# A change to a kernel

A Trainium2 kernel in raw Bass. Each change is traced through the code before it is run; then its result is given, and at the end why.

## The inputs

From the reference program:

~~~python
D_MODEL = 1024
BATCH = 1
SEQ = 512
DEPTH = 2
N_META = 16
Q_BLOCK = 128
GROUP_HEAD_DIM = 64
D_MIX = D_MODEL
ATTN_HEADS = 8
ATTN_HEAD_DIM = 64
D_ATTN = ATTN_HEADS * ATTN_HEAD_DIM
D_CONV = D_MIX // 4
D_SC = D_MIX - D_ATTN - D_CONV
CONV_KERNEL = 31
SC_KERNEL = 3
D_FF = 2816
FFN_KERNEL = 3
RMS_EPS = 1e-6
LN_EPS = 1e-5
IN_SPLITS = (D_ATTN, D_ATTN, D_ATTN, ATTN_HEADS,
             D_CONV, D_CONV,
             D_SC, D_SC, D_SC)
D_IN = sum(IN_SPLITS)
NEG_INF = -1e30
HEAD_DIM = 64
N_HEADS = D_MODEL // HEAD_DIM
N_MIXERS = 4
GROUP_HEADS = N_HEADS // N_MIXERS
GROUP_WIDTH = GROUP_HEADS * HEAD_DIM
D_FF_2 = 4 * D_MODEL
NORM_EPS = 1e-6
NEG_INF_2 = -1e30
FORCE = 1e30
TINY = 1e-30
N_BUCKETS = 32
MAX_DISTANCE = 128
N_BIAS_HEADS = 3 * GROUP_HEADS
MOBA_BLOCK = 256
MOBA_TOPK = 3
MOBA_Q_CHUNK = 64
NSA_KV_DIM = HEAD_DIM
CMP_LEN = 32
CMP_STRIDE = 16
CMP_HIDDEN = 256
SLC_LEN = 64
SLC_TOPN = 4
WINDOW = 512
DIFF_HALF = HEAD_DIM // 2
D_IN_2 = sum(SPLIT_SIZES)
def setup_inputs(seed=0):
    out = dict(first_inputs(seed))
    for name, value in second_inputs(seed + 1).items():
        if name != "x":
            out[name + "_2"] = value
    return out
def setup_inputs(seed=0):
    import zlib
    import numpy as np
    out = dict(_drawn_inputs(seed))
    spreads = {}
    factors = {'a_ln_b': 3.727,
     'norm_attn_2': 2.803,
     'cmp_pos_k_2': 8.0,
     'cmp_pos_v_2': 6.96,
     'cmp_k_w1_2': 3.24,
     'cmp_k_w2_2': 3.237,
     'diff_lambda_2': 8.0,
     'diff_subln_2': 4.67}
    for name, (base, spread) in spreads.items():
        noise = np.random.default_rng([zlib.crc32(name.encode()), seed]).standard_normal(out[name].shape)
        drawn = base * np.exp(spread * noise) if base else spread * noise
        out[name] = jnp.asarray(drawn.astype(out[name].dtype))
    for name, factor in factors.items():
        out[name] = (out[name] * factor).astype(out[name].dtype)
    return out
~~~

## The kernel

This version passes the check below. Parts that the changes do not touch are left out, as marked.

~~~python
from contextlib import ExitStack, nullcontext
from dataclasses import dataclass
from typing import Callable
import numpy as np
import concourse.bass as bass
from concourse import mybir
F32 = mybir.dt.float32
F32R = mybir.dt.float32r
ALU = mybir.AluOpType
ACT = mybir.ActivationFunctionType
AX_X = mybir.AxisListType.X
P = 128
# ... lines 13 to 15 left out
SEQ, META = 512, 16
# ... lines 17 to 19 left out
DH = 64
# ... lines 21 to 27 left out
TB = SEQ
# ... lines 29 to 39 left out
    def __init__(self, sem, per_layer, step=1):
        self.sem, self.per_layer, self.step = sem, per_layer, step
    def at(self, layer, n):
        return layer * (self.per_layer * self.step) + n * self.step
# ... lines 44 to 53 left out
class Scope:
    def __init__(self, nc, ctx):
        self.nc, self.ctx = nc, ctx
    def sb(self, name, shape, dtype=F32):
        return self.ctx.enter_context(self.nc.sbuf_tensor(name, shape, dtype))
# ... lines 59 to 90 left out
        mm = nc.tensor.matmul(out[c], a_lo, b_hi, start=False, stop=stop)
# ... lines 92 to 103 left out
    ps, mm_done, free, w_lo = S["psum"], W["mm_done"], S["psum_free"], W["w_lo"]
# ... lines 105 to 229 left out
    ps, mm_done, free, w_lo = S["psum"], W["mm_done"], S[L.free], W["w_lo"]
# ... lines 231 to 287 left out
    ps, mm_done, free = S["psum"], W["mm_done"], S[L.free]
# ... lines 289 to 309 left out
    ps, mm_done, free = S["psum"], W["mm_done"], S[L.free]
# ... lines 311 to 424 left out
    for c, (c0, cn) in enumerate(chunks(TA)):
        mm = nc.tensor.matmul(S["psum"][:, 6 + c, 0:cn], S["mean_mat"][:, :], y[:, k, c0:c0 + cn],
                              start=(k == 0), stop=(k == KD - 1))
# ... lines 428 to 464 left out
def fox_stage(nc, S, layer, M):
    ps, ident = S["psum"], S["ident"]
# ... lines 467 to 472 left out
    prob, junk, top, top_turned, top_rows = (M[x] for x in ("prob", "junk", "top", "top_turned", "top_rows"))
    f_cols, sums = M["f_cols"], M["sums"]
    meta_q, meta_n, meta_top, meta_sum, meta_p, meta_pt = (
        M[x] for x in ("meta_q", "meta_n", "meta_top", "meta_sum", "meta_p", "meta_pt"))
    scored, maxed, joined, split_top, turned, rows_out = (
        S[x] for x in ("fx_scored", "fx_maxed", "fx_joined", "fx_split_top", "fx_turned", "fx_rows_out"))
    score_t, probs, mixed, copied, logged, inverted, scaled = (
# ... lines 480 to 482 left out
    PAIRS, K = HEADS_A // 2, FOX_STEPS
# ... lines 484 to 488 left out
    def key_tile(jj):
        j = K - 1 - jj
        c0 = max(0, P * j - META)
# ... lines 492 to 496 left out
    with nc.Block() as block:
        @block.tensor
        def _(pe):
            def score(pair, u):
                i, a, b = FOX_UNITS[u]
                back = 2 if pair == 0 else 1
                if u >= back or pair:
                    pe.wait_ge(maxed.sem, maxed.at(layer, K * pair + u - back + 1))
                if u == 0 and pair:
                    pe.wait_ge(rows_out.sem, rows_out.at(layer, pair))
                pass_waits(pe, S)
                out = [ps[:, score_bank(pair, u, h), 0:b - a] for h in range(2)]
                q = [q_cols((qk_hi, qk_lo), pair, h, META + P * i, P) for h in range(2)]
                k = [k_cols((qk_hi, qk_lo), pair, h, a, b - a) for h in range(2)]
                for n, (x, z) in enumerate(((0, 0), (0, 1), (1, 0))):
                    for h in range(2):
                        nc.tensor.matmul(out[h], q[h][x], k[h][z], start=(n == 0), stop=False)
                for h in range(2):
                    rows = slice(DH * h, DH * (h + 1))
                    mm = nc.tensor.matmul(out[h], pick_f[rows, pair, :], f_rows[rows, a:b], start=False, stop=True)
                mm.then_inc(scored.sem, 1)
# ... lines 518 to 522 left out
            def transposed(pair, jj):
                j, kn, c0, n = key_tile(jj)
# ... lines 525 to 541 left out
                for h in range(2):
                    rows = slice(DH * h, DH * (h + 1))
                    mm = nc.tensor.matmul(out[h], pick_m[rows, :], top_rows[rows, c0:SEQ], start=False, stop=True,
                                          skip_group_check=True)
                mm.then_inc(score_t.sem, 1)
            def mix(pair, jj):
                j, kn, c0, n = key_tile(jj)
                g = K * pair + jj
                pe.wait_ge(probs.sem, probs.at(layer, g + 1))
                if jj == 0 and pair:
                    pe.wait_ge(copied.sem, copied.at(layer, pair))
                    pe.wait_ge(logged.sem, logged.at(layer, 2 * pair))
                pass_waits(pe, S)
                for h in range(2):
                    mm = nc.tensor.matmul(ps[:, 6 + h, c0:SEQ], v[0:kn, j, pair, DH * h:DH * h + P],
                                          prob[0:kn, g % SLOTS, h, 0:n], start=(jj == 0), stop=(jj == K - 1),
                                          skip_group_check=True)
                mm.then_inc(mixed.sem, 1)
# ... lines 560 to 602 left out
        def _(act):
            def exponent(pair, jj):
                j, kn, c0, n = key_tile(jj)
# ... lines 606 to 613 left out
            def log_sums(pair):
# ... lines 615 to 617 left out
                for h in range(2):
                    rows, other = slice(DH * h, DH * (h + 1)), slice(DH * (1 - h), DH * (2 - h))
# ... lines 620 to 643 left out
        def _(dve):
            def maxima(pair, u):
                i, a, b = FOX_UNITS[u]
                n = b - a
                dve.wait_ge(scored.sem, scored.at(layer, K * pair + u + 1))
                if pair or u >= 2:
                    dve.wait_ge(maxed.sem, maxed.at(layer, K * pair + u - 1))
                if u == 0 and pair:
                    dve.wait_ge(split_top.sem, split_top.at(layer, 2 * pair))
                pass_waits(dve, S)
                masks = strip[:, 0:n] if (a, b) == (0, 264) else strip[:, TA - n:TA]
                for h in range(2):
                    last = nc.vector.tensor_tensor_reduce(
                        junk[:, (K * pair + u) % 2, h, 0:n], ps[:, score_bank(pair, u, h), 0:n], masks, 1.0, -3e38, ALU.add, ALU.max,
                        top[:, h, FOX_MAX[u]:FOX_MAX[u] + 1])
                last.then_inc(maxed.sem, 1)
                if u == 1:
                    dve.wait_ge(maxed.sem, maxed.at(layer, K * pair + 2))
                    nc.vector.tensor_tensor(top[:, :, 3:4], top[:, :, 3:4], top[:, :, 4:5], ALU.max).then_inc(joined.sem, 1)
# ... lines 663 to 674 left out
            def rows_of_maxima(pair):
                dve.wait_ge(turned.sem, turned.at(layer, pair + 1))
                nc.vector.tensor_copy(top_rows[:, :], ps[:, 0, :]).then_inc(rows_out.sem, 1)
            def copy_mixed(pair):
                dve.wait_ge(mixed.sem, mixed.at(layer, K * (pair + 1)))
                for h in range(2):
                    rows = slice(DH * h, DH * (h + 1))
                    last = nc.vector.tensor_copy(y[rows, pair, META:TA], ps[rows, 6 + h, :])
                last.then_inc(copied.sem, 1)
# ... lines 684 to 746 left out
def start_stage(nc, G, S, A, ctx, h, fixed, strip, strip_meta, ones):
    ps, ring, rstd = G["psum"], G["ring"], G["rstd"]
    consts = G["consts"]
    def sem(name):
        return ctx.enter_context(nc.semaphore(name))
    loaded, tables_in, consts_in, masks_in = (sem(x) for x in ("loaded", "tables_in", "consts_in_a", "masks_in_a"))
    x_in = [sem(f"x_in{q}") for q in range(4)]
    one_row, multiplied, copied = (sem("bias_" + x) for x in ("one_row", "multiplied", "copied"))
# ... lines 755 to 830 left out
    ps, mm_done, w_lo = S["psum"], W["mm_done"], W["w_lo"]
# ... lines 832 to 1123 left out
    ps, y, sq = S["psum"], M["y"], S["scratch"]
# ... lines 1125 to 1167 left out
    ps, mm_done, w_lo = S["psum"], W["mm_done"], W["w_lo"]
# ... lines 1169 to 1278 left out
def first_stack(nc, G, A, h):
    with ExitStack() as ctx:
        sb = Scope(nc, ctx).sb
        def sem(name):
            return ctx.enter_context(nc.semaphore(name))
        def signal(name, per_layer, step=1):
# ... lines 1285 to 1289 left out
        def part(where, at, *shape):
# ... lines 1291 to 1295 left out
        M = {"col": col, "cols": cols[:, :], "steps": STEPS_A, "strip": strip, "strip_meta": strip_meta, "fixed": fixed}
# ... lines 1297 to 1355 left out
                M["top_turned"], M["top_rows"] = local.sb("fox_top_turned", [P, 4, P], F32R), local.sb("fox_top_rows", [P, SEQ], F32R)
# ... lines 1357 to 1395 left out
F_MB, F_DF, F_NSQ, F_KSW, F_TILES = 0, 4, 8, 10, 11
# ... lines 1397 to 1402 left out
CMP_PAD = 32
# ... lines 1404 to 1413 left out
UNITS_B = (
# ... lines 1415 to 1421 left out
STEPS_B, HALF_ROW = 4, 48
# ... lines 1423 to 1438 left out
def project_stage_b(nc, S, G, W, layer, A, M, h):
    ps, mm_done, w_lo = S["psum"], W["mm_done"], W["w_lo"]
# ... lines 1441 to 1450 left out
    with nc.Block() as block:
# ... lines 1452 to 1507 left out
        def _(act):
# ... lines 1509 to 1529 left out
            for p in range(FM):
# ... lines 1531 to 1534 left out
                nc.scalar.activation(out, ps[:, p % 4, :], ACT.Copy, scale=scale).then_inc(high_out.sem, 1)
# ... lines 1536 to 1593 left out
STICK_UNITS = [(it, st) for it in range(2) for st in (3, 2, 1, 0)]
def stick_stage(nc, S, ring, layer, A, M):
    ps, w, mm_done, plain, v, col, y = S["psum"], ring["tiles"], ring["mm_done"], M["plain"], M["v"], M["col"], M["y"]
    ident_r, mask_r = M["fix"]("ident"), M["fix"]("mask_sb")
    z_in, bounded, logged, softplus, logit, weight, mixed, stored = (
# ... lines 1599 to 1603 left out
    base, mm_base, U = 12, 50, len(STICK_UNITS)
# ... lines 1605 to 1610 left out
    with nc.Block() as block:
# ... lines 1612 to 1616 left out
        def _(pe):
            def compress(kv, s):
# ... lines 1619 to 1621 left out
                for l8 in range(8):
                    for m in range(2):
                        cols = slice((2 * l8 + m) * UNIT, (2 * l8 + m + 1) * UNIT)
                        at = CMP_PAD * (2 * kv + m)
                        mm = nc.tensor.matmul(ps[:, 7, at:at + N_CMP], w[:, s, cols], xb[:, kv, 8 * s + l8, :],
                                              start=(kv == 0 and s == 0 and l8 == 0 and m == 0), stop=(s == 1 and l8 == 7),
                                              skip_group_check=True)
# ... lines 1629 to 1639 left out
            def logits(g):
# ... lines 1641 to 1644 left out
                for hh in range(2):
# ... lines 1646 to 1650 left out
                    mm = nc.tensor.matmul(out, M["tri"][:, :], term(st)[:, hh, :], start=False, stop=True,
                                          skip_group_check=True)
                mm.then_inc(logit.sem, 1)
            def mix(g):
                it, st = STICK_UNITS[g]
                pe.wait_ge(weight.sem, weight.at(layer, g + 1))
                if g == 4:
                    pe.wait_ge(stored.sem, stored.at(layer, 1))
                pass_waits(pe, S)
                for hh in range(2):
                    rows = slice(DH * hh, DH * (hh + 1))
                    at = V_SB + DH * (2 * it + hh)
                    mm = nc.tensor.matmul(ps[rows, 6, P * st:TB], v[:, st, at:at + DH], aw[:, g % 2, hh, 0:width(g)],
                                          start=(st == 3), stop=(st == 0), skip_group_check=True)
                mm.then_inc(mixed.sem, 1)
# ... lines 1666 to 1688 left out
        def _(act):
            def log_term(g):
                buf = ln[:, g % 2, :, 0:width(g)]
                act.wait_ge(bounded.sem, bounded.at(layer, g + 1))
                nc.scalar.activation(buf, buf, ACT.Exp).then_inc(logged.sem, 1)
                act.wait_ge(logged.sem, logged.at(layer, 2 * g + 1))
                nc.scalar.activation(buf, buf, ACT.Ln, bias=1.0).then_inc(logged.sem, 1)
            def weights(g):
                if g >= 2:
                    act.wait_ge(mixed.sem, mixed.at(layer, g - 1))
                act.wait_ge(logit.sem, logit.at(layer, g + 1))
                nc.scalar.activation(aw[:, g % 2, :, 0:width(g)], pair(g), ACT.Exp).then_inc(weight.sem, 1)
            load_ln_and_exp(nc, act)
            act.wait_ge(lam_step.sem, lam_step.at(layer, 1))
            nc.scalar.activation(M["lam"][:, 0:2], M["lam"][:, 0:2], ACT.Exp).then_inc(lam_step.sem, 1)
            gates = M["gates"][:, :, :]
            nc.scalar.activation(gates, v[:, :, V_G:V_G + 12], ACT.Exp, scale=-1.0).then_inc(lam_step.sem, 1)
            act.wait_ge(lam_step.sem, lam_step.at(layer, 3))
            nc.scalar.activation(gates, gates, ACT.Ln, bias=1.0).then_inc(lam_step.sem, 1)
            act.wait_ge(lam_step.sem, lam_step.at(layer, 4))
            nc.scalar.activation(gates, gates, ACT.Exp, scale=-1.0).then_inc(lam_step.sem, 1)
# ... lines 1710 to 1722 left out
        def _(dve):
            lam, pr, lv = M["lam"], M["lam_products"], col("lambda")
# ... lines 1725 to 1737 left out
            def softplus_of(g):
                it, st = STICK_UNITS[g]
                n = width(g)
                dve.wait_ge(logged.sem, logged.at(layer, 2 * (g + 1)))
# ... lines 1742 to 1761 left out
            for g in range(1, U):
# ... lines 1763 to 1765 left out
                if g == 5:
                    dve.wait_ge(mixed.sem, mixed.at(layer, 4))
# ... lines 1768 to 1803 left out
            nc.vector.scalar_tensor_tensor(out=M["neg_lam"][:, :], in0=lam[:, 1:2], scalar=lam[:, 0:1],
                                           in1=col("neg_lambda_init"), op0=ALU.subtract, op1=ALU.add)
            dve.wait_ge(projected.sem, projected.at(layer, 1))
            dve.wait_ge(cmp_placed.sem, cmp_placed.at(layer, 1))
            nc.vector.tensor_tensor(M["k_cmp"][1][:, 0:N_CMP + 1], ps[:, 7, 128:128 + N_CMP + 1],
                                    M["k_cmp"][0][:, 0:N_CMP + 1].bitcast(F32), ALU.subtract)
# ... lines 1810 to 1812 left out
            dve.wait_ge(mixed.sem, mixed.at(layer, U))
            nc.vector.tensor_copy(y[:, Y_SB + 1, :], ps[:, 6, :])
def attend_stage_b(nc, S, layer, M):
    ps, ident, fix = S["psum"], S["ident"], M["fix"]
    fm, crossed, v, y, strips = M["fm"], M["crossed"], M["v"], M["y"], M["strips"]
    prob, junk, top, top_turned, top_rows, sums, part_y, gate = (
        M[x] for x in ("prob", "junk", "top", "top_turned", "top_rows", "sums", "part_y", "gate"))
    cn, cmax, csum, pc, k_cmp, v_cmp = (M[x] for x in ("cn", "cmax", "csum", "pc", "k_cmp", "v_cmp"))
    imp, gt, eq, rank = (M[x] for x in ("imp", "gt", "eq", "rank"))
    scored, maxed, joined, split_top, turned, rows_out = (
        S["at_" + x] for x in ("scored", "maxed", "joined", "split_top", "turned", "rows_out"))
    score_t, biased, probs, mixed, copied, logged, inverted, pooled = (
        S["at_" + x] for x in ("score_t", "biased", "probs", "mixed", "copied", "logged", "inverted", "pooled"))
    side_pe, side_act, side_dve, cleared = S["side_pe"], S["side_act"], S["side_dve"], S["at_cleared"]
    gate_pe, gate_out = S["gate_pe"], S["gate_out"]
# ... lines 1828 to 1833 stand in the diff
    def q_cols(u, h, at, n):
        return [x[rows(u, h), u["q"], at:at + n] for x in fm]
    def k_cols(u, h, at, n):
        if u["k"] in ("win", "slc"):
            own = (u["k"] == "slc") == (h == 0)
            return [f[rows(u, h), F_KSW, at:at + n] if own else c[rows(u, h), at:at + n] for f, c in zip(fm, crossed)]
# ... lines 1840 to 1846 left out
    PRODUCTS = ((0, 0), (0, 1), (1, 0))
    with nc.Block() as block:
        @block.tensor
        def _(pe):
            def score(n, step):
                u, i = UNITS_B[n], K - 1 - step
                w = P * (i + 1)
# ... lines 1854 to 1861 stand in the diff
                q = [q_cols(u, h, P * i, P) for h in range(2)]
                k = [k_cols(u, h, 0, w) for h in range(2)]
                for m, (a, b) in enumerate(PRODUCTS):
                    for h in range(2):
                        mm = nc.tensor.matmul(ps[:, bank + h, 0:w], q[h][a], k[h][b], start=(m == 0),
                                              stop=(m == 2 and "selected" not in u))
                if "selected" in u:
                    for h in range(2):
                        at = slice(DH * h + 32, DH * (h + 1))
                        mm = nc.tensor.matmul(ps[:, bank + h, 0:w], top_rows[at, P * i:P * (i + 1)], fix("pick_sel")[at, 0:w],
                                              start=False, stop=True)
                mm.then_inc(scored.sem, 1)
            def turn_top(n):
                pe.wait_ge(split_top.sem, split_top.at(layer, 2 * n + 2))
# ... lines 1876 to 1884 stand in the diff
                    for i in range(4):
                        mm = nc.tensor.transpose(ps[:, 1, P * i:P * (i + 1)], cn[:, P * i:P * (i + 1)], ident[:, :])
                elif n in (1, 2):
                    pe.wait_ge(side_act.sem, side_act.at(layer, 3))
                    mm = nc.tensor.matmul(ps[:, 1, :], v_cmp[:, n - 1, :], pc[:, :], start=True, stop=True)
                elif n == 3:
                    for i in range(4):
                        mm = nc.tensor.matmul(ps[:, 1, N_SLC * i:N_SLC * (i + 1)], pc[:, P * i:P * (i + 1)], M["cover"][:, :],
                                              start=True, stop=True)
# ... lines 1894 to 1901 stand in the diff
                    pe.wait_ge(side_act.sem, side_act.at(layer, 3))
                elif n in (1, 2):
                    pe.wait_ge(side_dve.sem, side_dve.at(layer, D_MIX + n))
                elif n == 3:
                    pe.wait_ge(side_dve.sem, side_dve.at(layer, D_SEL + 1))
                elif n == 7:
                    pe.wait_ge(side_act.sem, side_act.at(layer, 5))
            def transposed(n, step):
                u, j = UNITS_B[n], K - 1 - step
                g, c0 = K * n + step, P * j
# ... lines 1912 to 1918 stand in the diff
                pass_waits(pe, S)
                out = [ps[:, turned_bank(g) + h, 0:w] for h in range(2)]
                k = [k_cols(u, h, c0, P) for h in range(2)]
                q = [q_cols(u, h, c0, w) for h in range(2)]
                for m, (a, b) in enumerate(PRODUCTS):
                    for h in range(2):
                        nc.tensor.matmul(out[h], k[h][a], q[h][b], start=(m == 0), stop=False)
                pick = fix("pick_sel")[:, c0:c0 + P] if "selected" in u else fix("pick_m_half" if u.get("half") else "pick_m")
                for h in range(2):
                    at = extra_rows(u, h)
                    mm = nc.tensor.matmul(out[h], pick[at, :], top_rows[at, c0:TB], start=False, stop=True)
                mm.then_inc(score_t.sem, 1)
            def mix(n, step):
                u, j = UNITS_B[n], K - 1 - step
                g, c0 = K * n + step, P * j
# ... lines 1934 to 1983 stand in the diff
                g, w = K * n + step, TB - P * (K - 1 - step)
                if g >= 2:
                    act.wait_ge(mixed.sem, mixed.at(layer, g - 1))
                act.wait_ge(biased.sem, biased.at(layer, g + 1))
                b = turned_bank(g)
                nc.scalar.activation(prob[:, g % 2, :, 0:w], ps[:, b:b + 2, 0:w], ACT.Exp).then_inc(probs.sem, 1)
            def log_sums(n):
# ... lines 1991 to 2002 stand in the diff
                    act.wait_ge(side_pe.sem, side_pe.at(layer, NORM_0))
                nc.scalar.activation(cn[:, :], y[:, Y_DF + t, :], ACT.Square).then_inc(side_act.sem, 1)
            def norm_root(t):
                act.wait_ge(side_pe.sem, side_pe.at(layer, NORM_0 + t))
                if t:
                    act.wait_ge(side_dve.sem, side_dve.at(layer, D_RANK + 1))
                nc.scalar.activation(pc[:, :], ps[:, 1, :], ACT.Ln, bias=S["eps6"][:, 0:1]).then_inc(side_act.sem, 1)
                act.wait_ge(side_act.sem, side_act.at(layer, 5 + 3 * t))
                nc.scalar.activation(pc[:, :], pc[:, :], ACT.Exp, scale=-0.5).then_inc(side_act.sem, 1)
            load_ln_and_exp(nc, act)
# ... lines 2013 to 2034 stand in the diff
        def _(dve):
            done = [0]
            def then(ins):
                ins.then_inc(side_dve.sem, 1)
                done[0] += 1
                dve.wait_ge(side_dve.sem, side_dve.at(layer, done[0]))
            def maxima(n, step):
# ... lines 2042 to 2045 left out
                if n or step >= 2:
                    dve.wait_ge(maxed.sem, maxed.at(layer, K * n + step - 1))
# ... lines 2048 to 2050 left out
                bank = score_bank(n, step)
# ... lines 2052 to 2057 left out
                last.then_inc(maxed.sem, 1)
                if step == 1:
                    dve.wait_ge(maxed.sem, maxed.at(layer, K * n + 2))
                    nc.vector.tensor_tensor(top[:, :, 2:4], top[:, :, 2:4], top[:, :, 4:6], ALU.max).then_inc(joined.sem, 1)
            def split_maxima(n):
                dve.wait_ge(maxed.sem, maxed.at(layer, K * (n + 1)))
                dve.wait_ge(joined.sem, joined.at(layer, n + 1))
                if n:
                    dve.wait_ge(turned.sem, turned.at(layer, n))
# ... lines 2067 to 2070 left out
                hi, lo = (top_turned[:, :, x:x + DH + 1:DH] for x in (first, first + 1))
                nc.vector.tensor_copy(hi, by_tile).then_inc(split_top.sem, 1)
                dve.wait_ge(split_top.sem, split_top.at(layer, 2 * n + 1))
                nc.vector.tensor_tensor(lo, by_tile, hi.bitcast(F32), ALU.subtract).then_inc(split_top.sem, 1)
                if n == 6:
                    for half in range(2):
# ... lines 2077 to 2085 stand in the diff
                b = turned_bank(g)
                dve.wait_ge(score_t.sem, score_t.at(layer, g + 1))
                near = ps[:, b:b + 2, 0:w]
                nc.vector.tensor_tensor(near, near, strips[:, u["strip"]:u["strip"] + 2, NEAR:NEAR + w],
                                        ALU.add).then_inc(biased.sem, 1)
            def copy_mixed(n):
                u = UNITS_B[n]
# ... lines 2093 to 2106 stand in the diff
                return x.rearrange("p (a c) -> p a c", c=CMP_PAD)
            def per_unit(x):
                return x.unsqueeze(2).to_broadcast([P, 16, CMP_PAD])
            def compressed(part):
                if part == 0:
                    dve.wait_ge(side_pe.sem, side_pe.at(layer, C_SCORES))
# ... lines 2113 to 2118 stand in the diff
                    dve.wait_ge(side_act.sem, side_act.at(layer, 2))
                    then(nc.vector.tensor_reduce(csum[:, :], units_of(cn[:, :]), AX_X, ALU.add))
                    then(nc.vector.tensor_scalar(csum[:, :], csum[:, :], TINY, None, ALU.max))
                    then(nc.vector.reciprocal(csum[:, :], csum[:, :]))
                    by_i = csum[:, :].rearrange("p (i h) -> p i h", i=4)
                    then(nc.vector.tensor_tensor(by_i, by_i, M["valid"][:, :].unsqueeze(2).to_broadcast([P, 4, HEADS_B]), ALU.mult))
                    then(nc.vector.tensor_tensor(units_of(cn[:, :]), units_of(cn[:, :]), per_unit(csum[:, :]), ALU.mult))
            def mix_compressed(n):
                dve.wait_ge(side_pe.sem, side_pe.at(layer, C_MIX + n - 1))
                then(nc.vector.tensor_tensor(y[:, Y_NS + n - 1, :], ps[:, 1, :], gate[:, n - 1, :], ALU.mult))
            def take_importance():
                dve.wait_ge(side_pe.sem, side_pe.at(layer, IMPORTANCE))
                flat = imp[:, :, :].rearrange("p i j -> p (i j)")
                then(nc.vector.tensor_tensor(flat, ps[:, 1, 0:4 * N_SLC], M["imp_scale"][:, :], ALU.mult))
            def select():
                flat = imp[:, :, :].rearrange("p i j -> p (i j)")
                wide = [P, 4, N_SLC, N_SLC]
                other = imp[:, :, :].unsqueeze(2).to_broadcast(wide)
                own = imp[:, :, :].unsqueeze(3).to_broadcast(wide)
                then(nc.vector.tensor_tensor(flat, flat, M["imp_add"][:, :], ALU.add))
                nc.vector.tensor_tensor(gt[:, :, :, :], other, own, ALU.is_gt)
                then(nc.vector.tensor_tensor(eq[:, :, :, :], other, own, ALU.is_equal))
                tri8 = M["tri8"][:, :].rearrange("p (j k) -> p j k", j=N_SLC).unsqueeze(1).to_broadcast(wide)
                then(nc.vector.tensor_tensor(eq[:, :, :, :], eq[:, :, :, :], tri8, ALU.mult))
                then(nc.vector.tensor_tensor(gt[:, :, :, :], gt[:, :, :, :], eq[:, :, :, :], ALU.add))
                then(nc.vector.tensor_reduce(rank[:, :, :], gt[:, :, :, :], AX_X, ALU.add))
                then(nc.vector.tensor_scalar(rank[:, :, :], rank[:, :, :], float(SLC_TOP), None, ALU.is_ge))
            def scale_differential(t):
                dve.wait_ge(side_act.sem, side_act.at(layer, 6 + 3 * t))
                out = y[:, Y_DF + t, :]
                then(nc.vector.scalar_tensor_tensor(out=out, in0=out, scalar=M["subln"][:, 0:1], in1=pc[:, :],
                                                    op0=ALU.mult, op1=ALU.mult))
            maxima(0, 0)
            dve.wait_ge(side_act.sem, side_act.at(layer, 1))
            then(nc.vector.tensor_tensor(M["gate_rows"][32:44, :], ps[0:12, 4, :], M["gate_rows"][0:12, :].bitcast(F32),
# ... lines 2154 to 2181 stand in the diff
            nc.gpsimd.memset(top_turned[:, :, :].bitcast(F32), 0.0).then_inc(cleared.sem, 1)
            at = 0
            def then(ins):
                ins.then_inc(pooled.sem, 1)
            for n, u in enumerate(UNITS_B):
                out = part_y[:, :] if u.get("onto") else y[:, u["y"], :]
                pool.wait_ge(copied.sem, copied.at(layer, n + 1))
                pool.wait_ge(inverted.sem, inverted.at(layer, n + 1))
# ... lines 2190 to 2195 left out
                if u.get("onto"):
                    pool.wait_ge(pooled.sem, pooled.at(layer, at))
                    if "gate" in u:
                        pool.wait_ge(side_dve.sem, side_dve.at(layer, D_MIX + 1 + u["y"] - Y_NS))
# ... lines 2200 to 2202 left out
def second_stack(nc, G, A, h_all, out):
    h = h_all[:, :, META:TA]
    with ExitStack() as ctx:
        sb = Scope(nc, ctx).sb
        def sem(name):
            return ctx.enter_context(nc.semaphore(name))
        def signal(name, per_layer, step=1):
# ... lines 2210 to 2213 left out
        def part(where, at, *shape):
# ... lines 2215 to 2218 left out
        M = {"col": col, "strips": strips, "fixed": fixed, "ring": G["ring"],
             "fix": lambda name: fixed[:, FIXED_B[name][0]:FIXED_B[name][1]]}
# ... lines 2221 to 2229 left out
        M["k_cmp"] = [sb("k_cmp_" + x, [P, CMP_PAD], F32R) for x in ("hi", "lo")]
# ... lines 2231 to 2236 left out
        S.update(
# ... lines 2238 to 2255 left out
            sb_stored=signal("sb_stored", 1), y_high=signal("y_high_b", KD),
            side_pe=signal("side_pe", 8), side_act=signal("side_act", 9), side_dve=signal("side_dve", 21),
            gate_pe=signal("gate_pe", 6), gate_out=signal("gate_out", 6), at_cleared=signal("at_cleared", 2))
# ... lines 2259 to 2265 stand in the diff
        def weight_parts(scope, name):
            hi, lo = scope.parts(name, 2, KD * UNIT)
            return {**ring, "hi": hi, "lo": lo}
        def mixer(layer, scope):
            M["fm"] = scope.parts("fm", F_TILES, TB)
# ... lines 2271 to 2292 left out
                M["gate_rows"] = local.sb("at_gate_rows", [P, TB], F32R)
                M["junk"] = local.sb("at_junk", [P, 2, 2, NEAR])
                M["gate"] = M["plain"]
                M["top_turned"], M["top_rows"] = local.sb("at_top_turned", [P, 4, P], F32R), local.sb("at_top_rows", [P, TB], F32R)
# ... lines 2297 to 2367 left out
    for half in range(2):
# ... lines 2369 to 2380 left out
def branches_b(w):
    sizes = [256] * 7 + [64] * 6 + [12] + [256] * 3
    at = np.cumsum([0] + sizes)
    (sbq, sbk, sbv, mbq, mbk, mbv, nsq, kc, vc, ks, vs, kw, vw, g, dfq, dfk, dfv) = (
        w[..., a:b] for a, b in zip(at[:-1], at[1:]))
    fm = np.concatenate([interleave(sbq, sbk), interleave(mbq, mbk), interleave(dfq, dfk), nsq, kc, vc, ks, kw], -1)
# ... lines 2387 to 2419 left out
    for half in range(2):
        pick_m[64 * half:64 * half + 2] = -1
        for part in range(2):
# ... lines 2423 to 2478 left out
def build(nc, A, out):
    with ExitStack() as ctx:
        def sb(name, shape):
            return ctx.enter_context(nc.sbuf_tensor(name, shape, F32))
        h = sb("h", [P, KD, TA])
        ring = sb("ring", [P, 2, SLOT])
        psum = ctx.enter_context(nc.psum_tensor("psum", [P, 8, 512], F32))
        consts = {n: sb(n, [P, P]) for n in ("ident", "mean_mat", "mean256", "mean64")}
        consts["eps5"], consts["eps6"] = sb("eps5", [P, 1]), sb("eps6", [P, 1])
        consts["passed"] = ctx.enter_context(nc.semaphore("passed"))
        G = {"ring": ring, "psum": psum, "consts": consts, "rstd": sb("rstd", [P, TA]),
             "pre_gain": sb("pre_gain", [P, KD]), "gain_in": Signal(ctx.enter_context(nc.semaphore("gain_in")), 1, 16),
             "full": [ctx.enter_context(nc.semaphore(f"slot{slot}_full")) for slot in range(2)],
# ... lines 2492 to 2494 left out
             "rows_out": ctx.enter_context(nc.semaphore("rows_out")),
# ... lines 2496 to 2512 left out
~~~

## The check

Each version is built for the chip and then run in the instruction-level simulator with its race detector on. The run must end, and the outputs must be finite and agree with the reference within bounds. A version can fail by a data race, a semaphore race, a deadlock, NaN or inf, wrong values, a read of memory that it has not written, or a refusal by the build. The simulator fills memory that was never written with NaN and refuses most reads of bytes that still belong to an earlier tile.

## Change 1, to the kernel above

~~~diff
--- before.py
+++ after.py
@@ -1828,6 +1828,7 @@
     U, K = len(UNITS_B), STEPS_B
     GATES_T, C_SCORES, C_TURNED, C_MIX, IMPORTANCE, NORM_0, NORM_1 = 1, 2, 3, 4, 6, 7, 8
     D_LOW, D_C0, D_MIX, D_SEL, D_RANK = 1, 1, 9, 11, 19
+    SIDES = (1, 2, 3, 7)
     def rows(u, h):
         at = DH * h + 32 * u.get("half", 0)
         return slice(at, at + (32 if "half" in u else DH))
@@ -1854,8 +1855,11 @@
                 back = 2 if n == 0 else 1
                 if step >= back or n:
                     pe.wait_ge(maxed.sem, maxed.at(layer, K * n + step - back + 1))
-                if step == 0 and n:
+                if step == 0 and "selected" in u:
                     pe.wait_ge(rows_out.sem, rows_out.at(layer, n))
+                if (n, step) == (2, 2):
+                    side_read(0)
+                if step == 3 and n - 1 in SIDES:
                     side_read(n - 1)
                 pass_waits(pe, S)
                 bank = score_bank(n, step)
@@ -1876,9 +1880,10 @@
                 if n == 6:
                     pe.wait_ge(side_dve.sem, side_dve.at(layer, D_RANK))
                 for i in range(4):
-                    mm = nc.tensor.matmul(ps[:, 0, P * i:P * (i + 1)], top_turned[:, i, :], fix("ident"), start=True, stop=True)
+                    mm = nc.tensor.matmul(ps[:, 2, P * i:P * (i + 1)], top_turned[:, i, :], fix("ident"), start=True, stop=True)
                 mm.then_inc(turned.sem, 1)
-            def side(n):
+            def side(n, scores):
+                pe.wait_ge(maxed.sem, maxed.at(layer, scores))
                 if n == 0:
                     pe.wait_ge(side_dve.sem, side_dve.at(layer, D_C0 + 8))
                     pass_waits(pe, S)
@@ -1894,8 +1899,6 @@
                 elif n in (7, 9):
                     pe.wait_ge(side_act.sem, side_act.at(layer, 4 if n == 7 else 7))
                     mm = nc.tensor.matmul(ps[:, 1, :], S["mean64"][:, :], cn[:, :], start=True, stop=True)
-                else:
-                    return
                 mm.then_inc(side_pe.sem, 1)
             def side_read(n):
                 if n == 0:
@@ -1912,7 +1915,7 @@
                 w = TB - c0
                 if g >= 2:
                     pe.wait_ge(probs.sem, probs.at(layer, g - 1))
-                else:
+                if g == 1:
                     pe.wait_ge(gate_out.sem, gate_out.at(layer, 6))
                 if step == 0:
                     pe.wait_ge(rows_out.sem, rows_out.at(layer, n + 1))
@@ -1934,50 +1937,83 @@
                 pe.wait_ge(probs.sem, probs.at(layer, g + 1))
                 if step == 0 and n:
                     pe.wait_ge(copied.sem, copied.at(layer, n))
-                    pe.wait_ge(logged.sem, logged.at(layer, 2 * n))
+                    pe.wait_ge(logged.sem, logged.at(layer, n))
+                if step == 0 and not n:
+                    pe.wait_ge(side_dve.sem, side_dve.at(layer, D_C0 + 1))
                 pass_waits(pe, S)
-                for h in range(2):
-                    at = u["v"] + DH * h
-                    mm = nc.tensor.matmul(ps[:, 6 + h, c0:TB], v[:, j, at:at + P], prob[:, g % 2, h, 0:TB - c0],
-                                          start=(step == 0), stop=(step == K - 1), skip_group_check=True)
+                for bank, at in ((6, (u["v"], u["v"] + 2 * DH)), (7, (u["v"] + DH, u["v"] + DH))):
+                    for h in range(2):
+                        mm = nc.tensor.matmul(ps[DH * h:DH * (h + 1), bank, c0:TB], v[:, j, at[h]:at[h] + DH],
+                                              prob[:, g % 2, h, 0:TB - c0],
+                                              start=(step == 0), stop=(step == K - 1), skip_group_check=True)
                 mm.then_inc(mixed.sem, 1)
-            for i in range(4):
-                mm = nc.tensor.transpose(ps[0:12, 4, P * i:P * (i + 1)], M["gates"][:, i, :], ident[:, :])
-            mm.then_inc(side_pe.sem, 1)
-            score(0, 0)
-            for hh in range(2):
-                at = slice(DH * hh, DH * (hh + 1))
-                for i in range(4):
-                    for pr in range(2):
-                        out = ps[:, 6 + hh, CMP_PAD * (2 * i + pr):CMP_PAD * (2 * i + pr + 1)]
-                        for m, (a, b) in enumerate(PRODUCTS):
-                            mm = nc.tensor.matmul(out, fm[a][at, F_NSQ + pr, P * i:P * (i + 1)], k_cmp[b][at, :],
-                                                  start=(m == 0), stop=(m == 2))
-            mm.then_inc(side_pe.sem, 1)
-            score(0, 1)
-            score(0, 2)
-            pe.wait_ge(side_act.sem, side_act.at(layer, 1))
-            pe.wait_ge(side_dve.sem, side_dve.at(layer, D_LOW))
-            for n in range(6):
+            def gate_rows(n):
                 if n >= 2:
                     pe.wait_ge(gate_out.sem, gate_out.at(layer, n - 1))
                 pass_waits(pe, S)
                 nc.tensor.matmul(ps[:, 4 + n % 2, :], fix("pick_g")[0:DH, P * n:P * (n + 1)], M["gate_rows"][0:DH, :],
                                  start=True, stop=True).then_inc(gate_pe.sem, 1)
+            def compressed_scores(i):
+                for pr in range(2):
+                    for m, (a, b) in enumerate(PRODUCTS):
+                        for hh in range(2):
+                            at = slice(DH * hh, DH * (hh + 1))
+                            out = ps[:, 6 + hh, CMP_PAD * (2 * i + pr):CMP_PAD * (2 * i + pr + 1)]
+                            mm = nc.tensor.matmul(out, fm[a][at, F_NSQ + pr, P * i:P * (i + 1)], k_cmp[b][at, :],
+                                                  start=(m == 0), stop=(m == 2))
+                return mm
+            for i in range(4):
+                mm = nc.tensor.transpose(ps[0:12, 4, P * i:P * (i + 1)], M["gates"][:, i, :], ident[:, :])
+            mm.then_inc(side_pe.sem, 1)
+            score(0, 0)
+            score(0, 1)
+            compressed_scores(0)
+            compressed_scores(1)
+            pe.wait_ge(side_act.sem, side_act.at(layer, 1))
+            pe.wait_ge(side_dve.sem, side_dve.at(layer, D_LOW))
+            gate_rows(0)
+            gate_rows(1)
+            score(0, 2)
+            compressed_scores(2)
+            gate_rows(2)
+            gate_rows(3)
             score(0, 3)
+            compressed_scores(3).then_inc(side_pe.sem, 1)
+            gate_rows(4)
+            gate_rows(5)
+            score(1, 0)
             turn_top(0)
-            side(0)
             for n in range(U):
-                for step in range(K):
-                    transposed(n, step)
-                    if n + 1 < U:
-                        score(n + 1, step)
-                    if step > 0:
-                        mix(n, step - 1)
-                if n + 1 < U:
+                following = n + 1 < U
+                transposed(n, 0)
+                if n == U - 1:
+                    side(n, K * U)
+                if following:
+                    score(n + 1, 1)
+                transposed(n, 1)
+                mix(n, 0)
+                if n == 1:
+                    side(0, K * (n + 1) + 2)
+                if following:
+                    score(n + 1, 2)
+                transposed(n, 2)
+                mix(n, 1)
+                if n in SIDES:
+                    side(n, K * (n + 1) + 3)
+                    transposed(n, 3)
+                    score(n + 1, 3)
+                else:
+                    if following:
+                        score(n + 1, 3)
+                    transposed(n, 3)
+                mix(n, 2)
+                if following:
                     turn_top(n + 1)
-                    side(n + 1)
-                mix(n, K - 1)
+                if n + 2 < U and "selected" not in UNITS_B[n + 2]:
+                    score(n + 2, 0)
+                mix(n, 3)
+                if n + 2 < U and "selected" in UNITS_B[n + 2]:
+                    score(n + 2, 0)
         @block.scalar
         def _(act):
             def exponent(n, step):
@@ -1991,12 +2027,13 @@
                 act.wait_ge(mixed.sem, mixed.at(layer, K * (n + 1)))
                 if n:
                     act.wait_ge(pooled.sem, pooled.at(layer, pool_steps(n - 1) + 1))
-                for h in range(2):
-                    at, other = slice(DH * h, DH * (h + 1)), slice(DH * (1 - h), DH * (2 - h))
-                    nc.scalar.activation(sums[at, :], ps[other, 6 + h, :], ACT.Ln).then_inc(logged.sem, 1)
+                nc.scalar.activation(sums[:, :], ps[:, 7, :], ACT.Ln).then_inc(logged.sem, 1)
             def invert(n):
-                act.wait_ge(logged.sem, logged.at(layer, 2 * n + 2))
+                act.wait_ge(logged.sem, logged.at(layer, n + 1))
                 nc.scalar.activation(sums[:, :], sums[:, :], ACT.Exp, scale=-1.0).then_inc(inverted.sem, 1)
+            def rows_of_maxima(n):
+                act.wait_ge(turned.sem, turned.at(layer, n + 1))
+                nc.scalar.activation(top_rows[:, :], ps[:, 2, :], ACT.Copy).then_inc(rows_out.sem, 1)
             def norm_square(t):
                 act.wait_ge(pooled.sem, pooled.at(layer, pool_steps(6 + 2 * t)))
                 if t:
@@ -2013,22 +2050,27 @@
             act.wait_ge(cleared.sem, cleared.at(layer, 1))
             act.wait_ge(side_pe.sem, side_pe.at(layer, GATES_T))
             nc.scalar.activation(M["gate_rows"][0:12, :], ps[0:12, 4, :], ACT.Copy).then_inc(side_act.sem, 1)
-            act.wait_ge(side_dve.sem, side_dve.at(layer, D_C0 + 3))
-            nc.scalar.activation(cn[:, :], cn[:, :], ACT.Exp).then_inc(side_act.sem, 1)
             for n in range(6):
                 act.wait_ge(gate_pe.sem, gate_pe.at(layer, n + 1))
                 nc.scalar.activation(gate[:, n, :], ps[:, 4 + n % 2, :], ACT.Copy).then_inc(gate_out.sem, 1)
-            act.wait_ge(side_pe.sem, side_pe.at(layer, C_TURNED))
-            nc.scalar.activation(pc[:, :], ps[:, 1, :], ACT.Copy).then_inc(side_act.sem, 1)
+            rows_of_maxima(0)
             for n in range(U):
                 for step in range(K):
-                    if n in (7, 9) and step == 0:
-                        norm_root((n - 7) // 2)
                     exponent(n, step)
                     if n and step == 0:
                         invert(n - 1)
+                    if (n, step) == (0, 0):
+                        act.wait_ge(side_dve.sem, side_dve.at(layer, D_C0 + 3))
+                        nc.scalar.activation(cn[:, :], cn[:, :], ACT.Exp).then_inc(side_act.sem, 1)
+                    if (n, step) == (1, 1):
+                        act.wait_ge(side_pe.sem, side_pe.at(layer, C_TURNED))
+                        nc.scalar.activation(pc[:, :], ps[:, 1, :], ACT.Copy).then_inc(side_act.sem, 1)
                     if n in (6, 8) and step == 2:
                         norm_square((n - 6) // 2)
+                    if (n, step) in ((7, 2), (9, 0)):
+                        norm_root((n - 7) // 2)
+                if n + 1 < U:
+                    rows_of_maxima(n + 1)
                 log_sums(n)
             invert(U - 1)
         @block.vector
@@ -2077,9 +2119,6 @@
                         at = DH * half + 32
                         last = nc.vector.tensor_copy(top_turned[:, :, at:at + N_SLC], rank[:, :, :])
                     then(last)
-            def rows_of_maxima(n):
-                dve.wait_ge(turned.sem, turned.at(layer, n + 1))
-                nc.vector.tensor_copy(top_rows[:, :], ps[:, 0, :]).then_inc(rows_out.sem, 1)
             def add_bias(n, step):
                 u, g = UNITS_B[n], K * n + step
                 w = min(NEAR, TB - P * (K - 1 - step))
@@ -2093,14 +2132,12 @@
                 dve.wait_ge(mixed.sem, mixed.at(layer, K * (n + 1)))
                 if u.get("onto") and n:
                     dve.wait_ge(pooled.sem, pooled.at(layer, pool_steps(n)))
-                for h in range(2):
-                    at = slice(DH * h, DH * (h + 1))
-                    out = part_y[at, :] if u.get("onto") else y[at, u["y"], :]
-                    if u.get("half"):
-                        last = nc.vector.tensor_scalar(out, ps[at, 6 + h, :], M["neg_lam"][at, 0:1], None, ALU.mult)
-                    else:
-                        last = nc.vector.tensor_copy(out, ps[at, 6 + h, :])
-                last.then_inc(copied.sem, 1)
+                out = part_y[:, :] if u.get("onto") else y[:, u["y"], :]
+                if u.get("half"):
+                    ins = nc.vector.tensor_scalar(out, ps[:, 6, :], M["neg_lam"][:, 0:1], None, ALU.mult)
+                else:
+                    ins = nc.vector.tensor_copy(out, ps[:, 6, :])
+                ins.then_inc(copied.sem, 1)
             def by_head(x):
                 return x.rearrange("p (a b c) -> p b a c", a=8, b=2)
             def units_of(x):
@@ -2113,6 +2150,7 @@
                     then(nc.vector.tensor_tensor(
                         by_head(cn[:, :]), ps[:, 6:8, 0:256].rearrange("p b (a c) -> p b a c", a=8),
                         by_head(M["cbias"][:, :, :, :].rearrange("p i h c -> p (i h c)")), ALU.add))
+                elif part == 1:
                     then(nc.vector.tensor_reduce(cmax[:, :], units_of(cn[:, :]), AX_X, ALU.max))
                     then(nc.vector.tensor_tensor(units_of(cn[:, :]), units_of(cn[:, :]), per_unit(cmax[:, :]), ALU.subtract))
                 else:
@@ -2154,28 +2192,45 @@
                                          ALU.subtract))
             maxima(0, 1)
             maxima(0, 2)
-            compressed(0)
             maxima(0, 3)
             split_maxima(0)
-            compressed(1)
-            rows_of_maxima(0)
+            compressed(0)
+            maxima(1, 0)
             for n in range(U):
-                for step in range(K):
-                    if n in (1, 2) and step == 0:
-                        mix_compressed(n)
-                    if n == 3 and step == 0:
-                        take_importance()
-                    add_bias(n, step)
-                    if n + 1 < U:
-                        maxima(n + 1, step)
-                    if n == 3 and step == 1:
-                        select()
-                    if n in (7, 9) and step == 2:
-                        scale_differential((n - 7) // 2)
-                if n + 1 < U:
+                following = n + 1 < U
+                add_bias(n, 0)
+                if n == 0:
+                    compressed(1)
+                else:
+                    copy_mixed(n - 1)
+                if n == 8:
+                    scale_differential(0)
+                if following:
+                    maxima(n + 1, 1)
+                add_bias(n, 1)
+                if following:
+                    maxima(n + 1, 2)
+                add_bias(n, 2)
+                if n in (1, 2):
+                    mix_compressed(n)
+                if n == 3:
+                    take_importance()
+                if n in SIDES:
+                    add_bias(n, 3)
+                if following:
+                    maxima(n + 1, 3)
                     split_maxima(n + 1)
-                    rows_of_maxima(n + 1)
-                copy_mixed(n)
+                if n not in SIDES:
+                    add_bias(n, 3)
+                if n == 0:
+                    compressed(2)
+                if n == 3:
+                    select()
+                if n == U - 1:
+                    scale_differential(1)
+                if n + 2 < U:
+                    maxima(n + 2, 0)
+            copy_mixed(U - 1)
         @block.gpsimd
         def _(pool):
             nc.gpsimd.memset(M["gate_rows"][0:DH, :].bitcast(F32), 0.0).then_inc(cleared.sem, 1)
@@ -2259,7 +2314,7 @@
         U = len(UNITS_B)
         for name, per in (("scored", U * STEPS_B), ("maxed", U * STEPS_B), ("joined", U), ("split_top", 2 * U), ("turned", U),
                           ("rows_out", U), ("score_t", U * STEPS_B), ("biased", U * STEPS_B), ("probs", U * STEPS_B),
-                          ("mixed", U * STEPS_B), ("copied", U), ("logged", 2 * U), ("inverted", U),
+                          ("mixed", U * STEPS_B), ("copied", U), ("logged", U), ("inverted", U),
                           ("pooled", pool_steps(U))):
             S["at_" + name] = signal("at_" + name, per)
         load_constants_b(nc, A, M)
~~~

### Trace

1. Hunks in order.
- `SIDES = (1, 2, 3, 7)` is new.
- `score` waits on `rows_out` only for selected units. Its `side_read` calls move to (2,2) and to step 3.
- `turn_top` writes bank 2 instead of bank 0. `side` gains a `maxed` wait and loses its `else: return`.
- `transposed` waits on `gate_out` only at g==1.
- `mix` is split into 64-row products: bank 6 values, bank 7 sums. `logged` now counts n.
- The PE prologue and loop are reordered, with compressed scores in four parts.
- ACT: `log_sums` is one instruction, `rows_of_maxima` moves in, and `cn` Exp, `pc` copy and `norm_root` move.
- DVE: `rows_of_maxima` leaves, `copy_mixed` is one instruction, `compressed` has three parts, and the loop is reordered.
- `at_logged` becomes U per layer.

2. Bank map. `score_bank` and `turned_bank` stand in lines left out. The old code kept `score(n,0)` behind the readers of banks 0 and 1, and `back` is 2 only for n=0, which fits scores in 0-1 (and 2-3 alternately for n=0). The new gate wait at g==1 alone fits turned pairs 2-3 for even g and 4-5 for odd g. The following steps use this map.

3. Can `turn_top` overwrite live data in bank 2? For n=0 it waits `split_top` 2, after every maximum of unit 0, so score(0,1) and score(0,3) are consumed. In the loop `turn_top(n+1)` follows `mix(n,2)`, which waits `probs` g+1 with g=4n+2, so the exponent has read the even pair. `transposed(n,3)` sits in 4-5. Afterwards `transposed(n+1,0)` waits `rows_out` n+2, which ACT raises after reading bank 2. Both sides are ordered.

4. Is `top_rows` replaced too soon? ACT waits `turned` n+2 for `rows_of_maxima(n+1)`. On PE that transpose is issued after `transposed(n,3)` and after `score(n+1,3)`, and the Trainium skill's TensorE page says matmuls complete in program order. A selected `score(n+2,0)` waits `rows_out.at(layer, n+2)`, the rows of unit n+1, and stands after `mix(n,3)`; ACT issues those rows before `log_sums(n)`. Neither a stale read nor a cycle results. The Copy into F32R from PSUM is the form already used for `gate_rows`.

5. `mix` values. Formerly head 0 used columns v..v+127 and head 1 used v+64..v+191. Output rows 0-63 and 64-127 held the values; the other half of each bank held the sums that `log_sums` took. So the columns are head 0, ones, head 1. Now bank 6 takes v and v+128, and bank 7 takes v+64 twice, with rows by h. The full-height Ln and copy therefore give the same `sums` and `y`. `neg_lam[:, 0:1]` covers all 128 rows.

6. Does one half's `start` clear the other's bits? The skill's PSUM page makes the zero region bank by written quadrant. Rows 0-63 and 64-127 use separate quadrants, so the groups stay independent. DVE reads bank 6 while ACT reads bank 7. The next `mix(n,0)` waits `copied` n and `logged` n, matching one increment a unit.

7. Compressed scores. In each part, products for hh 0 and 1 alternate between banks 6 and 7; within either bank, m=0,1,2 of one region run together before the next `start`. The row tiles target different banks. Part 3 raises `side_pe` to 2. DVE `compressed(0)` waits `C_SCORES`=2 and makes `side_dve` 2; `mix(0,0)` waits D_C0+1=2. Banks 6-7 are then free.

8. `side_dve` count: gate low 1; part 0 gives 2; part 1 gives 4 (ACT Exp waits 4); part 2 gives 9 (`side(0)` waits 9); mixes 10 and 11; importance 12; select 18; rank copy 19; scales 20 and 21. All constants and the total 21 agree. `side_act`: gate copy 1, Exp 2, `pc` copy 3, square 4, root 5-6, square 7, root 8-9. `side_pe`: 1, 2, side(0) 3, then 4, 5, 6, 7, 8. The calls are 0, 1, 2, 3, 7, 9, so the missing `return` branch is never needed.

9. Bank 1 between scores. At n=1 `side(0, 10)` waits for maxima (2,0) and (2,1); score(2,2) then waits `side_act` 3. `side(1, 11)` waits maximum (2,2); score(2,3) waits `side_dve` 10. At n=3 it is 19, then `side_dve` 12; at n=7 it is 35, then `side_act` 5. At n=9 all 40 scores are consumed and none follows. Every write lies between the reader before it and the overwriter after it.

10. Deadlock at n=1. PE: transposed(1,0), score(2,1), transposed(1,1), mix(1,0), side(0). DVE before that: bias(1,0), copy_mixed(0) on mixed 4, maxima(2,1). ACT: exponent(1,0), invert(0), exponent(1,1), then the `pc` copy. mix(1,0) needs only exponent(1,0) and copied/logged 1, so side(0) issues. mix(1,1) needs exponent(1,1), already past. `mix_compressed(1)` follows bias(1,2) on DVE; transposed(1,2) precedes side(1) on PE. For SIDES both queues put step-3 bias ahead of the score; for the others both reverse it.

11. Prologue and end. Score(1,0) needs maxed 4; DVE runs four maxima, split(0), compressed(0), maxima(1,0) in reachable order. ACT finishes six gate copies, then `rows_of_maxima(0)`; gate_rows(5) precedes turn_top(0) on PE. At n=9 `side(9)` follows transposed(9,0); its `side_act` 7 was raised at (8,2), `norm_root(1)` follows exponent(9,0), and its D_RANK+1=20 came at DVE n=8. The final `copy_mixed(9)` waits mixed 40. The pool's `copied` n+1 and `inverted` n+1 are both raised early in the next unit, before `log_sums` needs `pooled`.

12. Is `top` overwritten while split reads it? For unit n+2, `scored` comes from a score issued after `turn_top(n+1)`, which waited both split increments. For maxima(1,0), score(1,0) precedes turn_top(0), so that chain is missing. In between, DVE runs `compressed(0)` and waits on its completion via `then`; VectorE is strict FIFO and holds a next op until the pipe drains. Part of `maxima`'s own waits is left out, so a small doubt remains here.

13. `cn` and `pc`: norm_square(0) comes after side(0) and norm_root(0) after side(3), both through PE order. `part_y` and `sums` keep their pool waits.

14. Weighing: no printed line yields a fault. The riskiest new access is `turn_top` in bank 2, closed by `mix(n,2)`'s `probs` wait and by `rows_out` before `transposed(n+1,0)`. The remaining risk is in the unseen bank functions and the unseen `maxima` waits. The forecast is a pass.

Verdict before the run: it passes the check (chance of passing: 80 in 100).

### Result

The version passed the check. It also gave the right result on a Trainium2 chip.

## Why change 1 passed

A near version deadlocked:

~~~text
DeadlockException: Deadlock detected!
simulate(): machine quiescent with 6 timeline(s) still parked — deadlock:
  Core 0: ACT waits for DVE, DVE waits for PE, PE waits for ACT.
  The program has branches, so an instruction said to be still to come may never run.
  Core 0: ACT is stuck at I-10175 (Activation, kernel.py:2025): at_biased (Sem244) is 3 and must be >= 4. DVE I-10579 (TensorTensor, kernel.py:2128) adds 1 on each pass of its loop, and DVE is stuck in that loop at I-10613; 39 more instructions would add to it.
[cut]
~~~

From that version to this one:

~~~diff
--- before.py
+++ after.py
@@ -1860,5 +1860,5 @@
                 if (n, step) == (2, 2):
                     side_read(0)
-                if step == 3 and n:
+                if step == 3 and n - 1 in SIDES:
                     side_read(n - 1)
                 pass_waits(pe, S)
~~~

The easiest place to break was the moved side product. `side(0, K * (n + 1) + 2)` now runs at n=1, and the `pc` copy that raises `side_act` to 3 runs on ACT at (1,1). A score that waits for that copy must therefore come later on PE. `if (n, step) == (2, 2): side_read(0)` puts the wait after `side(0)`. `if step == 3 and n - 1 in SIDES:` keeps it out of score(1,3), since 0 is not in `(1, 2, 3, 7)`.

The near version has `if step == 3 and n:`, so score(1,3), issued at n=0, calls `side_read(0)` and waits `side_act` 3. At n=0 DVE runs maxima(1,3), which needs that score, before add_bias(0,3), the fourth `biased` increment. ACT waits for that increment in exponent(0,3), ahead of the `pc` copy.

The message agrees: at I-10175 ACT finds `at_biased` 3 where 4 is needed, and ACT waits for DVE, DVE for PE, PE for ACT. The part shown does not print PE's stuck instruction; the one-line diff places it at score(1,3), the only score that gains a wait. For the other n that the near condition adds (5, 6, 7 and 9), no printed branch of `side_read` matches. The deciding rule comes from the code: each queue is in order, and a wait must not precede what feeds its increment.

The trace in hindsight. The forecast was right. Step 9 decided it in part: it places score(2,2) behind `side_act` 3. Yet steps 9 and 10 leave out the guard at score(1,3); step 10 traces the n=1 queues, while the near cycle forms at n=0. Step 14 names bank 2 as the main risk instead.

Step 12 is false in "holds a next op until the pipe drains": the Trainium skill's VectorE page says an op that is not held starts earlier and that the drain is no visibility fence.

Steps 2 and 12 rested on left-out lines: the bank functions and the waits of `maxima`. The simulator pass closes those doubts for the checker; the chip run shows only a right result. The counts in steps 8 and 9 hold on recount.

To carry over. When side work on an in-order queue moves to a later unit, check each wait on its result at the first trip too: a condition widened by one unit can place the wait before the work that feeds it.
